# A change to a kernel

A Trainium2 kernel in raw Bass. Each change is traced through the code before it is run; then its result is given, and at the end why.

## The inputs

From the reference program:

~~~python
D_MODEL = 1024
BATCH = 1
SEQ = 1024
DEPTH = 1
MIX_WIDTH = D_MODEL
HEAD_GROUP_DIM = 64
MLA_HEADS = 8
MLA_NOPE_DIM = 64
MLA_ROPE_DIM = 32
MLA_V_DIM = HEAD_GROUP_DIM
MLA_Q_RANK = 256
MLA_KV_RANK = 128
ROPE_THETA = 10000.0
Q_BLOCK = 128
HYENA_CHANNELS = MIX_WIDTH - MLA_HEADS * MLA_V_DIM
HYENA_GROUPS = HYENA_CHANNELS // HEAD_GROUP_DIM
HYENA_ORDER = 2
SHORT_CONV = 3
FILTER_BANDS = 16
FILTER_EMB = 2 * FILTER_BANDS + 1
FILTER_HIDDEN = 64
DECAY_TARGET = 1e-2
FAST_DECAY_PCT = 0.3
SLOW_DECAY_PCT = 1.5
MAX_DECAY = math.log(DECAY_TARGET) / FAST_DECAY_PCT
MIN_DECAY = math.log(DECAY_TARGET) / SLOW_DECAY_PCT
N_GROUPS = MLA_HEADS + HYENA_GROUPS
IN_COLS = MLA_Q_RANK + MLA_KV_RANK + MLA_ROPE_DIM + (HYENA_ORDER + 1) * HYENA_CHANNELS
IN_SPLITS = (MLA_Q_RANK, MLA_Q_RANK + MLA_KV_RANK, MLA_Q_RANK + MLA_KV_RANK + MLA_ROPE_DIM)
FFN_HIDDEN = 2816
FFN_RES = 0.5
EPS = 1e-6
kernel_name = 'hymba_mla_hyena_macaron'
~~~

The reference program's inputs, by name, type and shape:

~~~text
x: float32 [1, 1024, 1024]
ffn1_norm_g: float32 [1, 1024]
ffn1_w_gate: float32 [1, 1024, 2816]
ffn1_w_up: float32 [1, 1024, 2816]
ffn1_w_down: float32 [1, 2816, 1024]
mix_norm_g: float32 [1, 1024]
w_in: float32 [1, 1024, 1952]
q_norm_g: float32 [1, 256]
w_uq: float32 [1, 256, 768]
kv_norm_g: float32 [1, 128]
w_ukv: float32 [1, 128, 1024]
hyena_conv_w: float32 [1, 3, 1536]
hyena_conv_b: float32 [1, 1536]
filt_w1: float32 [1, 33, 64]
filt_b1: float32 [1, 64]
filt_w2: float32 [1, 64, 64]
filt_b2: float32 [1, 64]
filt_w3: float32 [1, 64, 2048]
filt_freq: float32 [1, 64]
hyena_d: float32 [1, 2, 512]
head_norm_g: float32 [1, 1024]
w_out: float32 [1, 1024, 1024]
ffn2_norm_g: float32 [1, 1024]
ffn2_w_gate: float32 [1, 1024, 2816]
ffn2_w_up: float32 [1, 1024, 2816]
ffn2_w_down: float32 [1, 2816, 1024]
final_norm_g: float32 [1024]
~~~

## The kernel

This version passes the check below. Parts that the changes do not touch are left out, as marked.

~~~python
import math
from contextlib import ExitStack
import numpy as np
import concourse.bass as bass
import concourse.mybir as mybir
F32 = mybir.dt.float32
F32R = mybir.dt.float32r
ACT = mybir.ActivationFunctionType
ALU = mybir.AluOpType
AXX = mybir.AxisListType.X
P = 128
SEQ = 1024
D = 1024
KT = D // P
TT = SEQ // P
HALF = 512
FFN = 2816
EPS = 1e-6
Q_RANK, KV_RANK, ROPE = 256, 128, 32
HEADS, NOPE, VD = 8, 64, 64
QK = NOPE + ROPE
C = 512
HID = 64
# ... lines 24 to 28 left out
ds = bass.ds
# ... lines 30 to 34 left out
    hi = ((bits + 0x7FF + ((bits >> 12) & 1)) & 0xFFFFF000).astype(np.uint32).view(np.float32)
# ... lines 36 to 59 left out
    lo, hi = math.log(1e-2) / 1.5, math.log(1e-2) / 0.3
# ... lines 61 to 69 left out
class Chip:
    def __init__(self, nc, ctx):
        self.nc, self.sems = nc, []
        self.small_at = -(-nc.sbuf_base // 64) * 64
        self.small_end = self.small_at + 3072
        self.main = self.small_end
        self.ps = ctx.enter_context(nc.psum_tensor("ps", [P, 8 * HALF], F32))
    def at(self, name, kb, shape, dtype=F32):
        return self.nc.alloc_sbuf_tensor_at(name, shape, dtype, offset=self.main + int(kb * 1024))
# ... lines 79 to 86 left out
    def sem(self, name):
        self.sems.append(self.nc.alloc_semaphore(name=name))
        return self.sems[-1]
# ... lines 90 to 93 left out
    def bank(self, n, rows=P, cols=HALF):
        return self.ps[0:rows, n * HALF:n * HALF + cols]
    def pair(self, n, rows=P):
        return self.ps[0:rows, n * 2 * HALF:(n + 1) * 2 * HALF]
def three_pass(nc, outs, w_hi, w_lo, x_hi, x_lo, start, stop):
    for n, out in enumerate(outs):
        nc.tensor.matmul(out, w_hi, x_hi[n], start=start, stop=False)
        nc.tensor.matmul(out, w_hi, x_lo[n], start=False, stop=False)
    for n, out in enumerate(outs):
        last = nc.tensor.matmul(out, w_lo, x_hi[n], start=False, stop=stop)
    return last
def halves(x, k):
    return [x[:, k, 0:HALF], x[:, k, HALF:2 * HALF]]
class FeatureSplit:
    ADDED = KT - 2
    def __init__(self, chip, tag, src, gain, hi, lo, squares_kb, slots, root_kb, pair):
        self.nc, self.chip, self.src, self.gain, self.hi, self.lo, self.pair = chip.nc, chip, src, gain, hi, lo, pair
        self.slots = slots
        self.squares = chip.at(f"{tag}_squares", squares_kb, [P, slots, SEQ])
        self.rstd = chip.at(f"{tag}_rstd", root_kb, [P, SEQ])
        self.hi_ready, self.lo_ready = chip.sem(f"{tag}_hi_ready"), chip.sem(f"{tag}_lo_ready")
        self.squared, self.pair_added = chip.sem(f"{tag}_squared"), chip.sem(f"{tag}_pair_added")
        self.summed = chip.sem(f"{tag}_summed")
        self.rooted, self.rstd_ready = chip.sem(f"{tag}_rooted"), chip.sem(f"{tag}_rstd_ready")
    def scalar(self, act, k, src_ready, count):
        act.wait_ge(src_ready, count)
        self.round(act, k)
        self.square(act, k, src_ready, count)
    def round(self, act, k):
        self.nc.scalar.activation(self.hi[:, k, :], self.src[:, k, :], ACT.Copy,
                                  scale=self.gain[:, k:k + 1]).then_inc(self.hi_ready, 1)
    def square(self, act, k, src_ready, count):
        act.wait_ge(src_ready, count)
        if k >= self.slots:
            act.wait_ge(self.summed, (k - self.slots) // 2 + 1)
        self.nc.scalar.activation(self.squares[:, k % self.slots, :], self.src[:, k, :], ACT.Square).then_inc(self.squared, 1)
    def vector(self, dve, k):
        dve.wait_ge(self.hi_ready, k + 1)
        self.nc.vector.scalar_tensor_tensor(out=self.lo[:, k, :], in0=self.src[:, k, :], scalar=self.gain[:, k:k + 1],
                                            in1=self.hi[:, k, :].bitcast(F32), op0=ALU.mult,
                                            op1=ALU.subtract).then_inc(self.lo_ready, 1)
    def gpsimd(self, pool):
        for k in range(0, self.ADDED, 2):
            pool.wait_ge(self.squared, k + 2)
            a, b = self.squares[:, k % self.slots, :], self.squares[:, k % self.slots + 1, :]
            self.nc.gpsimd.tensor_tensor(a, a, b, ALU.add).then_inc(self.pair_added, 1)
    def tensor(self, pe, k):
        if k < self.ADDED:
            pe.wait_ge(self.pair_added, k // 2 + 1)
        else:
            pe.wait_ge(self.squared, k + 1)
        for n in range(2):
            last = self.nc.tensor.matmul(self.chip.bank(2 * self.pair + n), self.chip.ones[:, :],
                                         self.squares[:, k % self.slots, n * HALF:(n + 1) * HALF],
                                         start=(k == 0), stop=(k == KT - 1))
        last.then_inc(self.summed, 1)
    def root_of_mean(self, act):
        act.wait_ge(self.summed, KT // 2 + 1)
        self.nc.scalar.activation(self.rstd[:, :], self.chip.pair(self.pair), ACT.Sqrt, bias=self.chip.eps[:, 0:1],
                                  scale=1.0 / D).then_inc(self.rooted, 1)
    def invert(self, dve):
# ... lines 155 to 212 stand in the diff
    feat = chip.at("f_feat", 40, [EMB, SEQ])
    arg = chip.at("f_arg", 44, [HID, SEQ])
    turn = chip.at("f_turn", 48, [HID, SEQ])
    h1 = chip.at("f_h1", 52, [HID, SEQ])
# ... lines 217 to 236 left out
    hi_ready, lo_ready, absed, mag_ready, mag_summed = (s("f_hi_ready"), s("f_lo_ready"), s("f_absed"),
# ... lines 238 to 242 left out
    chip.spec_stored = spec_stored
# ... lines 244 to 262 left out
    with nc.Block() as block:
# ... lines 264 to 427 left out
        def _(dve):
# ... lines 429 to 448 left out
            for o in range(2):
                def mix(i, slot, o=o):
# ... lines 451 to 456 left out
                    done = nc.vector.tensor_tensor(mixd[slot][:, :, :], chip.pair(slot).rearrange("p (m c) -> p m c", m=2),
# ... lines 458 to 469 left out
                def low(i, slot, o=o):
                    dve.wait_ge(mixed, TT * o + i + 1)
                    dve.wait_ge(hi_ready, TT * o + i + 1)
                    nc.vector.tensor_tensor(at_tile(tap_lo, i), mixd[slot][:, :, :], at_tile(tap_hi, i).bitcast(F32),
                                            ALU.subtract).then_inc(lo_ready, 1)
# ... lines 475 to 521 left out
    def __init__(self, chip, tag, w_gate, w_up, w_down, xT, norm, kb):
        self.chip, self.nc, self.xT, self.norm = chip, chip.nc, xT, norm
        self.w_in = (w_gate, w_up)
        self.w_down = w_down
        self.wgu = [[[chip.at(f"{tag}_w{m}{s}{hl}", kb["wgu"] + 16 * s + 8 * m + 4 * hl, [P, KT, P], F32R) for hl in range(2)]
                     for m in range(2)] for s in range(2)]
        self.wd = [chip.at(f"{tag}_wd{hl}", kb["wd"] + 8 * hl, [P, 2, D], F32R) for hl in range(2)]
        self.gu_raw = [chip.at(f"{tag}_gu_raw{m}", kb["gu_raw"][m], [P, KT, 2 * P]) for m in range(2)]
        self.d_raw = chip.at(f"{tag}_d_raw", kb["d_raw"], [P, 2, D])
        self.h = [[chip.at(f"{tag}_h{g}{hl}", kb["h"] + 16 * g + 8 * hl, [P, 2, SEQ], F32R) for hl in range(2)]
                  for g in range(2)]
        self.h_whole = [chip.at(f"{tag}_h_whole{g}", kb["h"] + 16 * g + 8, [P, 2, SEQ]) for g in range(2)]
        self.gu_loaded, self.d_loaded = chip.sem(f"{tag}_gu_loaded"), chip.sem(f"{tag}_d_loaded")
        self.gu_hi, self.gu_ready = chip.sem(f"{tag}_gu_hi"), chip.sem(f"{tag}_gu_ready")
        self.d_hi, self.d_ready = chip.sem(f"{tag}_d_hi"), chip.sem(f"{tag}_d_ready")
        self.gate_done, self.up_done = chip.sem(f"{tag}_gate_done"), chip.sem(f"{tag}_up_done")
        self.gate_scaled, self.silu_done = chip.sem(f"{tag}_gate_scaled"), chip.sem(f"{tag}_silu_done")
        self.silu_scaled, self.h_made = chip.sem(f"{tag}_silu_scaled"), chip.sem(f"{tag}_h_made")
        self.h_hi, self.h_ready = chip.sem(f"{tag}_h_hi"), chip.sem(f"{tag}_h_ready")
        self.d_done, self.y_added = chip.sem(f"{tag}_d_done"), chip.sem(f"{tag}_y_added")
    def load_gu(self, sp, g, which=(0, 1)):
# ... lines 543 to 548 left out
    def round_gu(self, act, g, s, which=(0, 1)):
# ... lines 550 to 556 left out
    def rest_gu(self, dve, g, s, which=(0, 1)):
# ... lines 558 to 569 left out
    def run(self, split_here, after=None):
        nc, chip, STEPS, norm = self.nc, self.chip, self.STEPS, self.norm
# ... lines 572 to 759 left out
class ColumnWeights:
    def __init__(self, chip, tag, weights, raw_kb, split_kb):
        self.chip, self.nc, self.weights = chip, chip.nc, weights
        self.raw = [chip.at(f"{tag}_raw{s}", raw_kb + 4 * s, [P, KT, P]) for s in range(2)]
        self.split = [[chip.at(f"{tag}_split{s}{hl}", split_kb + 8 * s + 4 * hl, [P, KT, P], F32R) for hl in range(2)]
                      for s in range(2)]
        self.loaded = [chip.sem(f"{tag}_loaded{s}") for s in range(2)]
        self.hi, self.ready, self.used = chip.sem(f"{tag}_hi"), chip.sem(f"{tag}_ready"), chip.sem(f"{tag}_used")
    def load(self, sp, n, slot, col, cols=P):
        sp.dma_start(self.raw[slot][:, :, 0:cols],
                     self.weights.rearrange("(k p) c -> p k c", p=P)[:, :, ds(col, cols)]).then_inc(self.loaded[slot], 16)
    def round(self, act, n, slot, cols=P):
# ... lines 772 to 775 left out
    def rest(self, dve, n, slot, cols=P):
# ... lines 777 to 779 left out
    def product(self, pe, n, slot, outs, x_hi, x_lo, done, cols=P):
        pe.wait_ge(self.ready, n + 1)
        for k in range(KT):
            last = three_pass(self.nc, outs, self.split[slot][0][:, k, 0:cols], self.split[slot][1][:, k, 0:cols],
                              halves(x_hi, k), halves(x_lo, k), k == 0, k == KT - 1)
        last.then_inc(self.used, 1)
HEAD_TILES = 4
HY_TILES = 3 * C // P
class MixerInput:
    def __init__(self, norm, weights):
        self.norm, self.weights = norm, weights
def mixer_in_block(chip, xT, residual, w, norm, cq, ckv, kr, v_hi, v_lo, gates, conv_w, conv_b, hyena):
    nc = chip.nc
    x_hi, x_lo, rstd = norm.hi, norm.lo, norm.rstd
    spilled = chip.sem("m_spilled")
    padded = [chip.at(f"m_padded{s}", 144 + 4.25 * s, [P, SEQ + 2]) for s in range(2)]
    conv = [chip.at(f"m_conv{s}", 184 + 4 * s, [P, SEQ]) for s in range(2)]
# ... lines 797 to 802 stand in the diff
    def col(n):
        return n * P if n < 3 else Q_RANK + KV_RANK
    with nc.Block() as block:
        @block.sync
        def _(sp):
            sp.dma_start(residual, xT[:]).then_inc(spilled, 16)
            hyena.load_table(sp, 0)
            for n in range(2, HEAD_TILES):
                sp.wait_ge(w.ready, n - 1)
                w.load(sp, n, n % 2, col(n), ROPE if n == 3 else P)
# ... lines 813 to 818 left out
        def _(pe):
            for n in range(HEAD_TILES):
                cols = ROPE if n == 3 else P
                if n >= 2:
                    pe.wait_ge(evacuated, n - 1)
                elif n == 1:
                    pe.wait_ge(norm.rooted, 1)
                w.product(pe, n, n % 2, [chip.bank(2 * (n % 2), cols), chip.bank(2 * (n % 2) + 1, cols)],
                          x_hi, x_lo, None, cols)
            def product(j, slot):
                pe.wait_ge(evacuated, HY0 + j - 1)
                w.product(pe, HY0 + j, slot, [chip.bank(2 * slot), chip.bank(2 * slot + 1)], x_hi, x_lo, None)
            def turn(j, slot):
                pe.wait_ge(conv_step, 3 * (j + 1))
                if not isinstance(j, int) or j >= 2:
                    pe.wait_ge(settled, j - 1)
                for i in range(TT):
                    start = (i // 4) + 2 * P * (i % 4)
                    at = (2 + slot) * 2 * HALF + i * P
                    last = nc.tensor.transpose(chip.ps[:, at:at + P], conv[slot][:, start:start + 2 * P - 1:2],
# ... lines 839 to 847 stand in the diff
                product(j + 1, 1)
                turn(j, 0)
            turn(HY_TILES - 1, 1)
        @block.scalar
        def _(act):
# ... lines 853 to 858 stand in the diff
            def round_v(j, slot):
                act.wait_ge(turned, j + 1)
                nc.scalar.activation(v_hi[:, :, j * P:(j + 1) * P], chip.pair(2 + slot).rearrange("p (i c) -> p i c", i=TT),
# ... lines 862 to 867 stand in the diff
                w.round(act, HY0 + j + 1, 1)
                w.round(act, HY0 + j + 2, 0)
            w.round(act, N - 1, 1)
        @block.vector
        def _(dve):
# ... lines 873 to 875 left out
            norm.invert(dve)
            for n in range(HEAD_TILES):
# ... lines 878 to 880 left out
                if n == 3:
                    dve.wait_ge(kr_copied, 1)
                    nc.vector.tensor_tensor(kr[NOPE:QK, :], kr[NOPE:QK, :], rstd[NOPE:QK, :],
                                            ALU.mult).then_inc(evacuated, 1)
                else:
                    dst = (cq[:, 0, :], cq[:, 1, :], ckv[:, 0, :])[n]
# ... lines 887 to 907 left out
            def v_low(j, slot):
                dve.wait_ge(v_rounded, j + 1)
                nc.vector.tensor_tensor(v_lo[:, :, ds(j * P, P)], tokens(slot),
                                        v_hi[:, :, ds(j * P, P)].bitcast(F32), ALU.subtract).then_inc(settled, 1)
            def gate(j, slot, dst):
                dve.wait_ge(turned, j + 1)
                nc.vector.tensor_copy(dst, tokens(slot)).then_inc(settled, 1)
            def step(group, k, slot):
# ... lines 916 to 920 left out
                if group == 0:
                    v_low(j, slot)
                else:
# ... lines 924 to 931 stand in the diff
            for k in range(C // P):
                step(2, k, k % 2)
class Hyena:
# ... lines 935 to 939 left out
    def __init__(self, chip, dram):
        self.chip, self.nc, self.dram = chip, chip.nc, dram
        self.table = [chip.at(f"y_table{k}", kb, [P, TT // 2, 2, 2, P], F32R) for k, kb in enumerate((192, 144, 152))]
        self.table_loaded = [chip.sem(f"y_table_loaded{k}") for k in range(self.SLOTS)]
    def load_table(self, sp, n):
        kind, a, b = self.ORDER[n % self.UNITS]
        row = (a * (2 if kind == "f" else WT) + b) * P
        src = self.dram["fwd" if kind == "f" else "inv"]
        sp.dma_start(self.table[n % self.SLOTS][:].bitcast(F32), src[row:row + P, :]).then_inc(
            self.table_loaded[n % self.SLOTS], 16)
    def run(self, v_hi, v_lo, gates):
        chip, nc, dram, UNITS, STEPS = self.chip, self.nc, self.dram, self.UNITS, self.STEPS
# ... lines 952 to 1111 left out
def attention_block(chip, dram, cq, ckv, kr, attn):
    nc = chip.nc
    cq_hi, cq_lo = (chip.at(f"a_cq{h}", 8 * h, [P, 2, SEQ], F32R) for h in range(2))
    ckv_hi, ckv_lo = (chip.at(f"a_ckv{h}", 16 + 4 * h, [P, 1, SEQ], F32R) for h in range(2))
    v_all = chip.at("a_v_all", 24, [P, TT, HEADS * VD])
    v_head = [[chip.at(f"a_v{k}{h}", 40 + 4.5 * k + 2.25 * h, [P, TT, VD + 1], F32R) for h in range(2)] for k in range(2)]
    q_head = [[chip.at(f"a_q{k}{h}", 49 + 8 * k + 4 * h, [QK, SEQ], F32R) for h in range(2)] for k in range(2)]
    k_head = [[chip.at(f"a_k{k}{h}", 65 + 8 * k + 4 * h, [QK, SEQ], F32R) for h in range(2)] for k in range(2)]
    q_row = chip.at("a_q_row", 81, [QK, SEQ])
    swapped = chip.at("a_swapped", 85, [QK, SEQ])
    probs = [chip.at(f"a_probs{k}", 89 + 4 * k, [P, SEQ]) for k in range(2)]
    wq_raw = [chip.at(f"a_wq_raw{k}", 97 + 0.75 * k, [P, 2, QK]) for k in range(2)]
    wk_raw = [chip.at(f"a_wk_raw{k}", 98.5 + 0.25 * k, [P, NOPE]) for k in range(2)]
    wq = [[chip.at(f"a_wq{k}{h}", 99 + 1.5 * k + 0.75 * h, [P, 2, QK], F32R) for h in range(2)] for k in range(2)]
    wk = [[chip.at(f"a_wk{k}{h}", 102 + 0.5 * k + 0.25 * h, [P, NOPE], F32R) for h in range(2)] for k in range(2)]
    wv_raw = chip.at("a_wv_raw", 103, [P, HEADS * VD])
    wv = [chip.at(f"a_wv{h}", 105 + 2 * h, [P, HEADS * VD], F32R) for h in range(2)]
    out_t = [chip.at(f"a_out_t{k}", 109 + k, [VD + 1, 2 * P]) for k in range(2)]
# ... lines 1130 to 1144 stand in the diff
    q_out, k_out = s("a_q_out"), s("a_k_out")
    q_rowed, q_swapped, q_roped = s("a_q_rowed"), s("a_q_swapped"), s("a_q_roped")
    q_hi, q_ready, k_hi, k_ready, v_hi, v_ready = (s("a_q_hi"), s("a_q_ready"), s("a_k_hi"), s("a_k_ready"),
                                                   s("a_v_hi"), s("a_v_ready"))
# ... lines 1149 to 1153 left out
    R = slice(NOPE, QK)
    SCALE = QK ** -0.5
    T_Q, T_K = 1, 3
    def peeled(eng, step):
        step(0, 0)
        with by_two(eng, 1, HEADS - 1) as h:
            step(h, 1)
            step(h + 1, 0)
        step(HEADS - 1, 1)
    def is_last(h):
# ... lines 1164 to 1189 stand in the diff
                if not (isinstance(h, int) and h >= HEADS - 2):
                    sp.wait_ge(w_ready, 2 * (h + 1))
                    load(h + 2, slot)
                if not is_last(h):
# ... lines 1194 to 1196 left out
                step(h, 1)
                step(h + 1, 0)
            for h in range(HEADS - 3, HEADS):
# ... lines 1200 to 1216 stand in the diff
                    last = three_pass(nc, [chip.bank(2 * pair, QK), chip.bank(2 * pair + 1, QK)], wq[slot][0][:, k, :],
                                      wq[slot][1][:, k, :], halves(cq_hi, k), halves(cq_lo, k), k == 0, k == 1)
                last.then_inc(q_out, 1)
            def project_k(h, slot, pair):
                pe.wait_ge(w_ready, 2 * h + 2)
                three_pass(nc, [chip.bank(2 * pair, NOPE), chip.bank(2 * pair + 1, NOPE)], wk[slot][0][:, :],
                           wk[slot][1][:, :], halves(ckv_hi, 0), halves(ckv_lo, 0), True, True).then_inc(k_out, 1)
            def score(h, t, slot, pair):
                if is_first(h) and t == 0:
# ... lines 1226 to 1230 left out
                tok = slice(start, start + 2 * P - 1, 2)
# ... lines 1232 to 1235 left out
            def turn(h, t):
                g = TT * h + t
                pe.wait_ge(exped, g + 1)
                for half in range(2):
                    if not (is_first(h) and t == 0):
                        pe.wait_ge(pt_ready, 2 * g + half - 1)
                    for kt in range(4):
                        last = nc.tensor.transpose(chip.bank(4 + half)[:, kt * P:(kt + 1) * P],
                                                   probs[t % 2][:, (4 * half + kt) * P:(4 * half + kt + 1) * P],
                                                   chip.ident[:, :])
                    last.then_inc(turned, 1)
            def weigh(h, b, half, slot):
                blk = 4 * h + b
                if half == 0:
# ... lines 1250 to 1252 left out
                    if b == 0:
                        pe.wait_ge(v_ready, h + 1)
                    if not (is_first(h) and b < 2):
                        pe.wait_ge(out_stored, blk - 1)
                bank = chip.bank(6 + b % 2, VD + 1, 2 * P)
                for kt in range(4 * half, 4 * half + 4):
                    last = three_pass(nc, [bank], v_head[slot][0][:, kt, :], v_head[slot][1][:, kt, :],
# ... lines 1260 to 1262 left out
            def turn_out(h, b):
                pe.wait_ge(out_copied, 4 * h + b + 1)
                for u in range(2):
                    at = (6 + b % 2) * HALF + 2 * P + (VD + 2) * u
# ... lines 1267 to 1274 stand in the diff
                for t in range(TT):
                    last_head = is_last(h)
                    if t < TT - 1 or not last_head:
                        nxt = (h, t + 1, slot) if t < TT - 1 else (h + 1, 0, 1 - slot)
                        if t + 1 == 1:
                            if is_first(h):
# ... lines 1281 to 1283 left out
                        elif t == T_Q + 1 and not last_head:
# ... lines 1285 to 1308 left out
        def _(pool):
            for k in range(2):
                nc.gpsimd.memset(v_head[k][0][:, :, VD:VD + 1].bitcast(F32), 1.0).then_inc(ones_set, 1)
# ... lines 1312 to 1347 stand in the diff
                    act.wait_ge(k_out, h)
                nc.scalar.activation(wq[slot][0][:, :, :], wq_raw[slot][:, :, :], ACT.Copy).then_inc(w_hi, 1)
                nc.scalar.activation(wk[slot][0][:, :], wk_raw[slot][:, :], ACT.Copy).then_inc(w_hi, 1)
            def take_q(h, pair):
                act.wait_ge(q_out, h + 1)
                if not is_first(h):
                    act.wait_ge(q_ready, h)
                nc.scalar.activation(q_row[:, :], chip.pair(pair, QK), ACT.Copy, scale=SCALE).then_inc(q_rowed, 1)
            def round_k(h, slot, pair):
# ... lines 1357 to 1359 left out
                nc.scalar.activation(k_head[slot][0][0:NOPE, :], chip.pair(pair, NOPE), ACT.Copy).then_inc(k_hi, 1)
            def round_v(h, slot):
                if not (isinstance(h, int) and h < 2):
                    act.wait_ge(weighted, 4 * (h - 1))
                nc.scalar.activation(v_head[slot][0][:, :, 0:VD], v_all[:, :, ds(h * VD, VD)], ACT.Copy).then_inc(v_hi, 1)
# ... lines 1365 to 1367 left out
            def exponent(h, t):
# ... lines 1369 to 1373 left out
                nc.scalar.activation(probs[t % 2][:, :], chip.pair(pair), ACT.Exp,
                                     bias=chip.negmax[:, t % 2:t % 2 + 1]).then_inc(exped, 1)
            def round_pt(h, t):
# ... lines 1377 to 1380 left out
                for half in range(2):
                    act.wait_ge(turned, 2 * g + half + 1)
                    nc.scalar.activation(pt[b % 2][0][:, 4 * half:4 * half + 4, u * P:(u + 1) * P],
                                         chip.bank(4 + half).rearrange("p (k q) -> p k q", k=4), ACT.Copy).then_inc(pt_hi, 1)
            def copy_out(h, b):
                blk = 4 * h + b
                act.wait_ge(weighted, blk + 1)
                if not (is_first(h) and b < 2):
                    act.wait_ge(out_turned, blk - 1)
                nc.scalar.activation(out_t[b % 2][:, :], chip.bank(6 + b % 2, VD + 1, 2 * P), ACT.Copy).then_inc(out_copied, 1)
            def store_out(h, b):
                act.wait_ge(out_turned, 4 * h + b + 1)
                at = (6 + b % 2) * HALF + 2 * P
                src = chip.ps[:, at:at + 2 * (VD + 2)].rearrange("p (u d) -> p u d", u=2)[:, :, 0:VD + 1]
# ... lines 1395 to 1402 stand in the diff
            def step(h, slot):
                more = not is_last(h)
                for t in range(TT):
                    if more and t == T_Q:
                        take_q(h + 1, 0)
                    elif more and t == T_K:
# ... lines 1409 to 1422 left out
                    if more:
                        if t == 0:
                            round_w(h + 1, 1 - slot)
                        elif t == 4:
                            round_v(h + 1, 1 - slot)
                        elif t == 5:
                            round_q(h + 1, 1 - slot)
            peeled(act, step)
            copy_out(HEADS - 1, 3)
            store_out(HEADS - 1, 2)
# ... lines 1433 to 1440 stand in the diff
            dve.wait_ge(k_swapped, 32)
            nc.vector.tensor_tensor(kr[R, :], kr[R, :], cos_row[R, :], ALU.mult).then_inc(k_rope_step, 1)
            nc.vector.tensor_tensor(swapped[R, :], swapped[R, :], sin_row[R, :], ALU.mult).then_inc(k_rope_step, 1)
            dve.wait_ge(k_rope_step, 2)
            nc.vector.tensor_tensor(kr[R, :], kr[R, :], swapped[R, :], ALU.add).then_inc(k_rope_step, 1)
            dve.wait_ge(k_rope_step, 3)
            for k in range(2):
# ... lines 1448 to 1460 stand in the diff
                                        k_head[slot][0][0:NOPE, :].bitcast(F32), ALU.subtract).then_inc(k_ready, 1)
            def rest_q(h, slot):
                dve.wait_ge(q_hi, h + 1)
                nc.vector.tensor_tensor(q_head[slot][1][:, :], q_row[:, :], q_head[slot][0][:, :].bitcast(F32),
                                        ALU.subtract).then_inc(q_ready, 1)
            def row_max(h, t):
                g = TT * h + t
                c = slice(t % 2, t % 2 + 1)
                dve.wait_ge(scored, g + 1)
                if not (is_first(h) and t < 2):
# ... lines 1471 to 1473 left out
                nc.vector.tensor_scalar(chip.negmax[:, c], chip.rowmax[:, c], -1.0, None, ALU.mult).then_inc(negmax, 1)
            def rest_pt(h, t):
                g = TT * h + t
                b, u = t // 2, t % 2
                for half in range(2):
                    dve.wait_ge(pt_hi, 2 * g + half + 1)
# ... lines 1480 to 1487 stand in the diff
                more = not is_last(h)
                for t in range(TT):
                    if t < TT - 1:
                        row_max(h, t + 1)
                    elif more:
# ... lines 1493 to 1501 left out
def mixer_out_block(chip, dram, w, attn, hyena, xT, norm, ffn):
    nc = chip.nc
    CT = D // P
    mix_hi = chip.at("o_mix_hi", 32, [P, CT, SEQ], F32R)
    mix_lo = chip.at("o_mix_lo", 64, [P, CT, SEQ], F32R)
    squares = [chip.at(f"o_squares{k}", 128 + 4 * k, [P, TT, 2, VD]) for k in range(2)]
# ... lines 1508 to 1511 left out
    x_loaded, weight_squared, squared, power_ready, rooted = (s("o_x_loaded"), s("o_weight_squared"), s("o_squared"),
                                                              s("o_power_ready"), s("o_rooted"))
    summed, inverted, normed_ready = s("o_summed"), s("o_inverted"), s("o_normed_ready")
# ... lines 1515 to 1519 left out
    with nc.Block() as block:
# ... lines 1521 to 1534 left out
        def _(pe):
            def turn(ct):
                pe.wait_ge(normed_ready, ct + 1)
                for r in range(2):
                    n = 2 * ct + r
                    if n >= 4:
                        pe.wait_ge(mix_ready, n - 3)
                    for tt in range(TT // 2):
                        last = nc.tensor.transpose(chip.bank(4 + n % 4)[:, tt * P:(tt + 1) * P],
                                                   normed[ct % 2][:, r * (TT // 2) + tt, :, :].rearrange("p h d -> p (h d)"),
                                                   chip.ident[:, :])
                    last.then_inc(turned, 1)
# ... lines 1547 to 1565 left out
        def _(act):
            def square(ct):
                if ct >= 2:
                    act.wait_ge(power_ready, ct - 1)
                nc.scalar.activation(squares[ct % 2][:, :, :, :], heads(ct), ACT.Square).then_inc(squared, 1)
# ... lines 1571 to 1652 left out
    gain = chip.at("e_gain", 32, [P, D])
    junk = chip.at("e_junk", 36, [P, D])
    y = [chip.at(f"e_y{k}", 40 + 4 * k, [P, D]) for k in range(2)]
    total, root = chip.e_total, chip.e_root
    s = chip.sem
    gain_loaded, turned, squared, rooted, scaled = (s("e_gain_loaded"), s("e_turned"), s("e_squared"), s("e_rooted"),
                                                    s("e_scaled"))
    rstd_ready, stored = s("e_rstd_ready"), [s("e_stored0"), s("e_stored1")]
# ... lines 1661 to 1702 left out
        chip = Chip(nc, ctx)
        chip.ident = chip.small("ident", [P, P])
        chip.ones = chip.small("ones", [P, P])
        chip.eps = chip.small("eps", [P, 1])
        gains = {}
        for name, tiles in (("ffn1_norm_g", KT), ("mix_norm_g", KT), ("ffn2_norm_g", KT), ("q_norm_g", 2),
                            ("kv_norm_g", 1), ("head_norm_g", KT)):
            gains[name] = chip.small(f"g_{name}", [P, tiles])
        chip.q_gain, chip.kv_gain, chip.head_gain = gains["q_norm_g"], gains["kv_norm_g"], gains["head_norm_g"]
        conv_w = chip.small("conv_w", [P, 3, HY_TILES])
        conv_b = chip.small("conv_b", [P, HY_TILES])
        chip.fw1 = chip.at("f_w1", 204, [EMB, HID])
        chip.fw2 = chip.at("f_w2", 204.25, [HID, HID])
        chip.fcol = chip.small("fcol", [HID, 3])
        chip.negmax = chip.small("negmax", [P, 2])
        chip.rowmax = chip.small("rowmax", [P, 2])
        chip.o_power = chip.small("o_power", [P, KT, 2 * TT])
        chip.o_rstd = chip.at("o_rstd", 201, [P, KT, 2 * TT])
        chip.o_weight2 = chip.at("o_weight2", 202, [P, TT, HEADS])
        chip.e_total = chip.small("e_total", [P, TT])
        chip.e_root = chip.small("e_root", [P, TT])
        chip.consts_ready = chip.sem("consts_ready")
# ... lines 1725 to 1747 left out
        cq = chip.at("cq", 128, [P, 2, SEQ])
        ckv = chip.at("ckv", 136, [P, 1, SEQ])
        kr = chip.at("kr", 140, [QK, SEQ])
# ... lines 1751 to 1771 left out
def kernel(**inputs):
# ... lines 1773 to 1775 left out
    arrays, dram = {}, {}
    for name in INPUTS:
# ... lines 1778 to 1782 left out
        dram[name] = nc.dram_tensor(f"in_{name}", a.shape, F32, kind="ExternalInput").ap()
    out = nc.dram_tensor("out_y", (SEQ, D), F32, kind="ExternalOutput")
    dram["out"] = out.ap()
    dram["residual"] = nc.dram_tensor("residual", (P, KT * SEQ), F32, kind="Internal").ap()
    dram["spectra"] = nc.dram_tensor("spectra", (2 * WT * P, 4 * C), F32, kind="Internal").ap()
# ... lines 1788 to 1790 left out
        dram[name] = nc.inline_tensor(a, name=f"c_{name}").ap()
# ... lines 1792 to 1794 left out
~~~

## The check

Each version is built for the chip and then run in the instruction-level simulator with its race detector on. The run must end, and the outputs must be finite and agree with the reference within bounds. A version can fail by a data race, a semaphore race, a deadlock, NaN or inf, wrong values, a read of memory that it has not written, or a refusal by the build. The simulator fills memory that was never written with NaN and refuses most reads of bytes that still belong to an earlier tile.

## Change 1, to the kernel above

~~~diff
--- before.py
+++ after.py
@@ -155,58 +155,35 @@
         dve.wait_ge(self.rooted, 1)
         self.nc.vector.reciprocal(self.rstd[:, :], self.rstd[:, :]).then_inc(self.rstd_ready, 1)
         dve.wait_ge(self.rstd_ready, 1)
-class FeatureNorm:
-    def __init__(self, chip, tag, src, tiles, gain, hi, lo, squares, root, scaled, pair=0):
+class LatentNorm:
+    def __init__(self, chip, tag, src, tiles, gain, squares, root, pair):
         self.nc, self.chip, self.src, self.tiles, self.gain = chip.nc, chip, src, tiles, gain
-        self.hi, self.lo, self.squares, self.root, self.scaled, self.pair = hi, lo, squares, root, scaled, pair
-        self.squared = chip.sem(f"{tag}_squared")
-        self.summed = chip.sem(f"{tag}_summed")
-        self.rooted = chip.sem(f"{tag}_rooted")
-        self.rstd_ready = chip.sem(f"{tag}_rstd_ready")
-        self.y_scaled = chip.sem(f"{tag}_y_scaled")
-        self.hi_ready = chip.sem(f"{tag}_hi_ready")
-        self.lo_ready = chip.sem(f"{tag}_lo_ready")
-    def scalar(self, act, src_ready=None):
-        nc = self.nc
-        for k in range(self.tiles):
-            if src_ready is not None:
-                act.wait_ge(src_ready, k + 1)
-            if k >= 2:
-                act.wait_ge(self.summed, k - 1)
-            nc.scalar.activation(self.squares[:, k % 2, :], self.src[:, k, :], ACT.Square).then_inc(self.squared, 1)
-        act.wait_ge(self.summed, self.tiles)
-        nc.scalar.activation(self.root[:, :], self.chip.pair(self.pair), ACT.Sqrt, bias=self.chip.eps[:, 0:1],
-                             scale=1.0 / (self.tiles * P)).then_inc(self.rooted, 1)
-        for k in range(self.tiles):
-            act.wait_ge(self.y_scaled, k + 1)
-            nc.scalar.activation(self.hi[:, k, :], self.scaled[:, k % 2, :], ACT.Copy).then_inc(self.hi_ready, 1)
-    def tensor(self, pe):
-        nc = self.nc
+        self.squares, self.root, self.pair = squares, root, pair
+        self.squared, self.summed, self.rooted = (chip.sem(f"{tag}_squared"), chip.sem(f"{tag}_summed"),
+                                                  chip.sem(f"{tag}_rooted"))
+        self.inverted, self.scaled = chip.sem(f"{tag}_inverted"), chip.sem(f"{tag}_scaled")
+    def square(self, act, k):
+        self.nc.scalar.activation(self.squares[:, k, :], self.src[:, k, :], ACT.Square).then_inc(self.squared, 1)
+    def sum(self, pe):
         for k in range(self.tiles):
             pe.wait_ge(self.squared, k + 1)
             for n in range(2):
-                last = nc.tensor.matmul(self.chip.bank(2 * self.pair + n), self.chip.ones[:, :],
-                                        self.squares[:, k % 2, n * HALF:(n + 1) * HALF],
-                                        start=(k == 0), stop=(k == self.tiles - 1))
-            last.then_inc(self.summed, 1)
-    def vector(self, dve):
-        nc = self.nc
+                last = self.nc.tensor.matmul(self.chip.bank(2 * self.pair + n), self.chip.ones[:, :],
+                                             self.squares[:, k, n * HALF:(n + 1) * HALF],
+                                             start=(k == 0), stop=(k == self.tiles - 1))
+        last.then_inc(self.summed, 1)
+    def root_of_mean(self, act):
+        act.wait_ge(self.summed, 1)
+        self.nc.scalar.activation(self.root[:, :], self.chip.pair(self.pair), ACT.Sqrt, bias=self.chip.eps[:, 0:1],
+                                  scale=1.0 / (self.tiles * P)).then_inc(self.rooted, 1)
+    def invert(self, dve):
         dve.wait_ge(self.rooted, 1)
-        nc.vector.reciprocal(self.root[:, :], self.root[:, :]).then_inc(self.rstd_ready, 1)
-        dve.wait_ge(self.rstd_ready, 1)
-        def low(k):
-            dve.wait_ge(self.hi_ready, k + 1)
-            nc.vector.tensor_tensor(self.lo[:, k, :], self.scaled[:, k % 2, :], self.hi[:, k, :].bitcast(F32),
-                                    ALU.subtract).then_inc(self.lo_ready, 1)
+        self.nc.vector.reciprocal(self.root[:, :], self.root[:, :]).then_inc(self.inverted, 1)
+    def scale(self, dve):
+        dve.wait_ge(self.inverted, 1)
         for k in range(self.tiles):
-            if k >= 2:
-                dve.wait_ge(self.lo_ready, k - 1)
-            nc.vector.scalar_tensor_tensor(out=self.scaled[:, k % 2, :], in0=self.src[:, k, :],
-                                           scalar=self.gain[:, k:k + 1], in1=self.root[:, :],
-                                           op0=ALU.mult, op1=ALU.mult).then_inc(self.y_scaled, 1)
-            if k >= 1:
-                low(k - 1)
-        low(self.tiles - 1)
+            self.nc.vector.scalar_tensor_tensor(out=self.src[:, k, :], in0=self.src[:, k, :], scalar=self.gain[:, k:k + 1],
+                                                in1=self.root[:, :], op0=ALU.mult, op1=ALU.mult).then_inc(self.scaled, 1)
 def filters_block(chip, dram, xT, norm, ffn, columns):
     nc = chip.nc
     x_in = [chip.at(f"x_in{k}", kb, [P, D]) for k, kb in enumerate((32, 36, 56, 60))]
@@ -797,6 +774,10 @@
     s = chip.sem
     evacuated, pads, conv_step = s("m_evacuated"), s("m_pads"), s("m_conv_step")
     kr_copied = s("m_kr_copied")
+    latent_squares = chip.at("m_latent_squares", 112, [P, 2, SEQ])
+    q_norm = LatentNorm(chip, "mq", cq, Q_RANK // P, chip.q_gain, latent_squares, chip.at("m_q_root", 120, [P, SEQ]), 2)
+    kv_norm = LatentNorm(chip, "mkv", ckv, KV_RANK // P, chip.kv_gain, latent_squares,
+                         chip.at("m_kv_root", 124, [P, SEQ]), 3)
     turned, v_rounded, settled = s("m_turned"), s("m_v_rounded"), s("m_settled")
     HY0 = HEAD_TILES
     N = HEAD_TILES + HY_TILES
@@ -839,9 +820,16 @@
                                                chip.ident[:, :])
                 last.then_inc(turned, 1)
             product(0, 0)
-            for j in range(1, 4):
-                product(j, j % 2)
-                turn(j - 1, (j - 1) % 2)
+            q_norm.sum(pe)
+            product(1, 1)
+            kv_norm.sum(pe)
+            pe.wait_ge(q_norm.rooted, 1)
+            turn(0, 0)
+            product(2, 0)
+            pe.wait_ge(kv_norm.rooted, 1)
+            turn(1, 1)
+            product(3, 1)
+            turn(2, 0)
             with by_two(pe, 4, HY_TILES) as j:
                 product(j, 0)
                 turn(j - 1, 1)
@@ -853,6 +841,9 @@
             norm.root_of_mean(act)
             for n in range(1, HEAD_TILES):
                 w.round(act, n + 1, (n + 1) % 2, ROPE if n + 1 == 3 else P)
+                if n >= 2:
+                    act.wait_ge(evacuated, n - 1)
+                    q_norm.square(act, n - 2)
             act.wait_ge(w.used, HEAD_TILES)
             nc.scalar.activation(kr[NOPE:QK, :], chip.pair(1, ROPE), ACT.Copy).then_inc(kr_copied, 1)
             act.wait_ge(spilled, 16)
@@ -862,6 +853,11 @@
                                      ACT.Copy).then_inc(v_rounded, 1)
             for j in range(C // P + 2):
                 w.round(act, HY0 + j + 1, 1 - j % 2)
+                if j == 0:
+                    q_norm.root_of_mean(act)
+                    kv_norm.square(act, 0)
+                elif j == 1:
+                    kv_norm.root_of_mean(act)
                 if 1 <= j <= C // P:
                     round_v(j - 1, (j - 1) % 2)
             with by_two(act, C // P + 2, HY_TILES - 2) as j:
@@ -924,8 +920,10 @@
                     gate(j, slot, gates[group - 1][:, :, ds(k * P, P)])
             w.rest(dve, HY0 + 1, 1)
             convolve(0, 0)
+            latents = (q_norm.invert, q_norm.scale, kv_norm.invert, kv_norm.scale)
             for k in range(C // P):
                 step(0, k, k % 2)
+                latents[k](dve)
             with by_two(dve, 0, C // P) as k:
                 step(1, k, 0)
                 step(1, k + 1, 1)
@@ -1130,15 +1128,10 @@
     pt = [[chip.at(f"a_pt{k}{h}", 144 + 16 * k + 8 * h, [P, TT, 2 * P], F32R) for h in range(2)] for k in range(2)]
     cos_row = chip.at("a_cos_row", 176, [QK, SEQ])
     sin_row = chip.at("a_sin_row", 180, [QK, SEQ])
-    squares, root, scaled = (chip.at("a_squares", 144, [P, 2, SEQ]), chip.at("a_root", 152, [P, SEQ]),
-                             chip.at("a_scaled", 156, [P, 2, SEQ]))
-    squares2, root2, scaled2 = (chip.at("a_squares2", 164, [P, 2, SEQ]), chip.at("a_root2", 172, [P, SEQ]),
-                                chip.at("a_scaled2", 89, [P, 2, SEQ]))
-    q_norm = FeatureNorm(chip, "aq", cq, Q_RANK // P, chip.q_gain, cq_hi, cq_lo, squares, root, scaled, 0)
-    kv_norm = FeatureNorm(chip, "akv", ckv, KV_RANK // P, chip.kv_gain, ckv_hi, ckv_lo, squares2, root2, scaled2, 1)
     s = chip.sem
     ropes_loaded, wv_loaded, k_swapped = s("a_ropes_loaded"), s("a_wv_loaded"), s("a_k_swapped")
     w_loaded = [s(f"a_w_loaded{k}") for k in range(2)]
+    latent_hi, latent_ready = s("a_latent_hi"), s("a_latent_ready")
     wv_hi, wv_ready, v_out, v_stored = s("a_wv_hi"), s("a_wv_ready"), s("a_v_out"), s("a_v_stored")
     k_rope_step, rope_hi, rope_ready, ones_set = (s("a_k_rope_step"), s("a_rope_hi"), s("a_rope_ready"), s("a_ones_set"))
     w_hi, w_ready = s("a_w_hi"), s("a_w_ready")
@@ -1164,26 +1157,35 @@
         return isinstance(h, int) and h == HEADS - 1
     def is_first(h):
         return isinstance(h, int) and h == 0
+    latents = [((cq_hi[:, k, :], cq_lo[:, k, :]), cq[:, k, :]) for k in range(2)]
+    latents.append(((ckv_hi[:, 0, :], ckv_lo[:, 0, :]), ckv[:, 0, :]))
+    def rotate_q(eng, ops, h):
+        eng.wait_ge(q_swapped, 32 * (h + 1))
+        ops.tensor_tensor(q_row[R, :], q_row[R, :], cos_row[R, :], ALU.mult).then_inc(q_roped, 1)
+        eng.wait_ge(q_roped, 3 * h + 1)
+        ops.tensor_tensor(swapped[R, :], swapped[R, :], sin_row[R, :], ALU.mult).then_inc(q_roped, 1)
+        eng.wait_ge(q_roped, 3 * h + 2)
+        ops.tensor_tensor(q_row[R, :], q_row[R, :], swapped[R, :], ALU.add).then_inc(q_roped, 1)
     with nc.Block() as block:
         @block.sync
         def _(sp):
+            def load(h, slot):
+                sp.dma_start(wq_raw[slot][:], dram["w_uq"].rearrange("(k p) c -> p k c", p=P)[:, :, ds(h * QK, QK)]
+                             ).then_inc(w_loaded[slot], 16)
+                sp.dma_start(wk_raw[slot][:], dram["w_ukv"][:, ds(h * 2 * VD, NOPE)]).then_inc(w_loaded[slot], 16)
+            load(0, 0)
             sp.dma_start(swapped[NOPE:NOPE + 16, :], kr[NOPE + 16:QK, :]).then_inc(k_swapped, 16)
             sp.dma_start(swapped[NOPE + 16:QK, :], kr[NOPE:NOPE + 16, :]).then_inc(k_swapped, 16)
             sp.dma_start(cos_row[R, :], dram["rope"][0:ROPE, :]).then_inc(ropes_loaded, 16)
             sp.dma_start(sin_row[R, :], dram["rope"][ROPE:2 * ROPE, :]).then_inc(ropes_loaded, 16)
             w_ukv = dram["w_ukv"].rearrange("k (h t d) -> k h t d", h=HEADS, t=2)
             sp.dma_start(wv_raw[:, :].rearrange("p (h d) -> p h d", h=HEADS), w_ukv[:, :, 1, :]).then_inc(wv_loaded, 16)
-            def load(h, slot):
-                sp.dma_start(wq_raw[slot][:], dram["w_uq"].rearrange("(k p) c -> p k c", p=P)[:, :, ds(h * QK, QK)]
-                             ).then_inc(w_loaded[slot], 16)
-                sp.dma_start(wk_raw[slot][:], dram["w_ukv"][:, ds(h * 2 * VD, NOPE)]).then_inc(w_loaded[slot], 16)
             def swap(h):
                 sp.wait_ge(q_rowed, h + 1)
                 if is_first(h):
                     sp.wait_ge(k_rope_step, 3)
                 sp.dma_start(swapped[NOPE:NOPE + 16, :], q_row[NOPE + 16:QK, :]).then_inc(q_swapped, 16)
                 sp.dma_start(swapped[NOPE + 16:QK, :], q_row[NOPE:NOPE + 16, :]).then_inc(q_swapped, 16)
-            load(0, 0)
             load(1, 1)
             swap(0)
             def step(h, slot):
@@ -1200,17 +1202,14 @@
                 step(h, h % 2)
         @block.tensor
         def _(pe):
-            q_norm.tensor(pe)
-            kv_norm.tensor(pe)
-            pe.wait_ge(wv_ready, 1)
-            pe.wait_ge(kv_norm.lo_ready, 1)
-            for i in range(TT):
-                if i >= 4:
-                    pe.wait_ge(v_stored, i - 3)
-                tok = slice(i * P, (i + 1) * P)
-                three_pass(nc, [chip.bank(4 + i % 4)], ckv_hi[:, 0, tok], ckv_lo[:, 0, tok], [wv[0][:, :]], [wv[1][:, :]],
-                           True, True).then_inc(v_out, 1)
-            pe.wait_ge(q_norm.lo_ready, 2)
+            def project_v():
+                pe.wait_ge(wv_ready, 1)
+                for i in range(TT):
+                    if i >= 4:
+                        pe.wait_ge(v_stored, i - 3)
+                    tok = slice(i * P, (i + 1) * P)
+                    three_pass(nc, [chip.bank(4 + i % 4)], ckv_hi[:, 0, tok], ckv_lo[:, 0, tok], [wv[0][:, :]],
+                               [wv[1][:, :]], True, True).then_inc(v_out, 1)
             def project_q(h, slot, pair):
                 pe.wait_ge(w_ready, 2 * h + 1)
                 for k in range(2):
@@ -1267,8 +1266,11 @@
                     last = nc.tensor.transpose(chip.ps[:, at:at + VD + 1], out_t[b % 2][:, u * P:(u + 1) * P],
                                                chip.ident[0:VD + 1, 0:VD + 1])
                 last.then_inc(out_turned, 1)
+            pe.wait_ge(latent_ready, 2)
             project_q(0, 0, 1)
+            pe.wait_ge(latent_ready, 3)
             project_k(0, 0, 0)
+            project_v()
             pe.wait_ge(q_rowed, 1)
             score(0, 0, 0, 1)
             def step(h, slot):
@@ -1312,36 +1314,21 @@
                 nc.gpsimd.memset(v_head[k][1][:, :, VD:VD + 1].bitcast(F32), 0.0).then_inc(ones_set, 1)
             pool.wait_ge(ones_set, 4)
             pool.wait_ge(ropes_loaded, 32)
-            def rotate_q(h):
-                if not is_first(h):
-                    pool.wait_ge(v_ready, h)
-                pool.wait_ge(q_swapped, 32 * (h + 1))
-                nc.gpsimd.tensor_tensor(q_row[R, :], q_row[R, :], cos_row[R, :], ALU.mult).then_inc(q_roped, 1)
-                pool.wait_ge(q_roped, 3 * h + 1)
-                nc.gpsimd.tensor_tensor(swapped[R, :], swapped[R, :], sin_row[R, :], ALU.mult).then_inc(q_roped, 1)
-                pool.wait_ge(q_roped, 3 * h + 2)
-                nc.gpsimd.tensor_tensor(q_row[R, :], q_row[R, :], swapped[R, :], ALU.add).then_inc(q_roped, 1)
             def rest_v(h, slot):
                 pool.wait_ge(q_roped, 3 * h + 3)
                 pool.wait_ge(v_hi, h + 1)
                 nc.gpsimd.tensor_tensor(v_head[slot][1][:, :, 0:VD], v_all[:, :, ds(h * VD, VD)],
                                         v_head[slot][0][:, :, 0:VD].bitcast(F32), ALU.subtract).then_inc(v_ready, 1)
             def step(h, slot):
-                rotate_q(h)
+                if not is_first(h):
+                    pool.wait_ge(v_ready, h)
+                    rotate_q(pool, nc.gpsimd, h)
                 rest_v(h, slot)
             peeled(pool, step)
         @block.scalar
         def _(act):
-            q_norm.scalar(act)
-            kv_norm.scalar(act)
-            act.wait_ge(wv_loaded, 16)
-            nc.scalar.activation(wv[0][:, :], wv_raw[:, :], ACT.Copy).then_inc(wv_hi, 1)
-            act.wait_ge(k_rope_step, 3)
-            for k in range(2):
-                nc.scalar.activation(k_head[k][0][R, :], kr[R, :], ACT.Copy).then_inc(rope_hi, 1)
-            for i in range(TT):
-                act.wait_ge(v_out, i + 1)
-                nc.scalar.activation(v_all[:, i, :], chip.bank(4 + i % 4), ACT.Copy).then_inc(v_stored, 1)
+            for dst, src in latents:
+                nc.scalar.activation(dst[0], src, ACT.Copy).then_inc(latent_hi, 1)
             def round_w(h, slot):
                 act.wait_ge(w_loaded[slot], 16 * (h - slot) + 32)
                 if not is_first(h):
@@ -1395,8 +1382,16 @@
                 dst = attn[:, 2 * b:2 * b + 2, ds(h, 1), 0:VD + 1].rearrange("p u h d -> p u (h d)")
                 nc.scalar.activation(dst, src, ACT.Copy).then_inc(out_stored, 1)
             round_w(0, 0)
+            act.wait_ge(wv_loaded, 16)
+            nc.scalar.activation(wv[0][:, :], wv_raw[:, :], ACT.Copy).then_inc(wv_hi, 1)
             take_q(0, 1)
             round_k(0, 0, 0)
+            act.wait_ge(k_rope_step, 3)
+            for k in range(2):
+                nc.scalar.activation(k_head[k][0][R, :], kr[R, :], ACT.Copy).then_inc(rope_hi, 1)
+            for i in range(TT):
+                act.wait_ge(v_out, i + 1)
+                nc.scalar.activation(v_all[:, i, :], chip.bank(4 + i % 4), ACT.Copy).then_inc(v_stored, 1)
             round_v(0, 0)
             round_q(0, 0)
             exponent(0, 0)
@@ -1433,8 +1428,17 @@
             store_out(HEADS - 1, 3)
         @block.vector
         def _(dve):
-            q_norm.vector(dve)
-            kv_norm.vector(dve)
+            for n, (dst, src) in enumerate(latents):
+                dve.wait_ge(latent_hi, n + 1)
+                nc.vector.tensor_tensor(dst[1], src, dst[0].bitcast(F32), ALU.subtract).then_inc(latent_ready, 1)
+            def rest_w(h, slot):
+                dve.wait_ge(w_hi, 2 * h + 1)
+                nc.vector.tensor_tensor(wq[slot][1][:, :, :], wq_raw[slot][:, :, :], wq[slot][0][:, :, :].bitcast(F32),
+                                        ALU.subtract).then_inc(w_ready, 1)
+                dve.wait_ge(w_hi, 2 * h + 2)
+                nc.vector.tensor_tensor(wk[slot][1][:, :], wk_raw[slot][:, :], wk[slot][0][:, :].bitcast(F32),
+                                        ALU.subtract).then_inc(w_ready, 1)
+            rest_w(0, 0)
             dve.wait_ge(wv_hi, 1)
             nc.vector.tensor_tensor(wv[1][:, :], wv_raw[:, :], wv[0][:, :].bitcast(F32), ALU.subtract).then_inc(wv_ready, 1)
             dve.wait_ge(ropes_loaded, 32)
@@ -1448,13 +1452,6 @@
                 dve.wait_ge(rope_hi, k + 1)
                 nc.vector.tensor_tensor(k_head[k][1][R, :], kr[R, :], k_head[k][0][R, :].bitcast(F32),
                                         ALU.subtract).then_inc(rope_ready, 1)
-            def rest_w(h, slot):
-                dve.wait_ge(w_hi, 2 * h + 1)
-                nc.vector.tensor_tensor(wq[slot][1][:, :, :], wq_raw[slot][:, :, :], wq[slot][0][:, :, :].bitcast(F32),
-                                        ALU.subtract).then_inc(w_ready, 1)
-                dve.wait_ge(w_hi, 2 * h + 2)
-                nc.vector.tensor_tensor(wk[slot][1][:, :], wk_raw[slot][:, :], wk[slot][0][:, :].bitcast(F32),
-                                        ALU.subtract).then_inc(w_ready, 1)
             def rest_k(h, slot, pair):
                 dve.wait_ge(k_hi, h + 1)
                 nc.vector.tensor_tensor(k_head[slot][1][0:NOPE, :], chip.pair(pair, NOPE),
@@ -1480,8 +1477,8 @@
                     view = [pt[b % 2][k][:, 4 * half:4 * half + 4, u * P:(u + 1) * P] for k in range(2)]
                     nc.vector.tensor_tensor(view[1], chip.bank(4 + half).rearrange("p (k q) -> p k q", k=4),
                                             view[0].bitcast(F32), ALU.subtract).then_inc(pt_ready, 1)
-            rest_w(0, 0)
             rest_k(0, 0, 0)
+            rotate_q(dve, nc.vector, 0)
             rest_q(0, 0)
             row_max(0, 0)
             def step(h, slot):
~~~

### Trace

1. Hunks, in order.
 - `FeatureNorm` becomes `LatentNorm`: it works in place on `src`, has five semaphores, and no hi/lo outputs.
 - `mixer_in_block` allocates `m_latent_squares` at 112–120 KiB, `m_q_root` at 120–124 and `m_kv_root` at 124–128. It uses PSUM pairs 2 and 3.
 - The mixer's PE stream unrolls j=0..3 around `q_norm.sum` and `kv_norm.sum`.
 - The mixer's ACT adds squares at n=2 and 3, and roots at j=0 and 1.
 - The mixer's DVE adds one `latents[k]` call after each `step(0,k,..)`.
 - In attention the old norms go. `latent_hi` and `latent_ready` are added, `rotate_q` is shared, `load(0,0)` is issued first, `project_v` follows `project_k`, ACT's wv/rope/v_all work moves after `round_w`/`round_k`, and DVE takes `rest_w(0,0)` early and the rotation of head 0.

2. Squares of cq. ACT at n=2 runs round 3, then `act.wait_ge(evacuated, 1)` and squares cq tile 0. At n=3 it runs round 4, waits for evacuated 2 and squares tile 1. DVE increments `evacuated` once per head tile, in order n=0,1,2,3. Can ACT stall a round that DVE needs? Tiles 0 and 1 need weights 0 and 1, already rounded by this point, and PE's n=2 product needs evacuated 1. The head loop's lines 878–880 are left out; if DVE prepares weight n+1 or n+2 there, the rounds through 3 are issued before the first new wait and round 4 before the second. No cycle appears in the printed lines.

3. Sum on PE. `product(0,0)` first waits evacuated 4+0-1=3. `q_norm.sum` then waits squared 1 and 2, writes banks 4 and 5 with start at k=0 and stop at k=1, and increments `summed` on its last matmul. ACT at j=0 issues round 5, waits `summed` 1, roots banks 4–5, then squares ckv. Is ckv written by then? ACT has no direct evacuated 3 wait, but `summed` carries it: PE waited for 3 before the sum. The ckv square overwrites squares slot 0, which q's matmuls read. The same `summed` wait covers that, as matmuls complete in program order.

4. `product(1,1)` needs weight 5, from ACT's round 5 (issued before the q root) and DVE's `w.rest(dve, HY0 + 1, 1)`. `kv_norm.sum` needs squared 1, issued by ACT after the q root; the q sum is already behind PE. At j=1 ACT runs round 6, whose slot 0 is released by `product(0,0)`, then roots kv. PE then waits q rooted, turns 0, runs product 2, waits kv rooted and turns 1. Round 7 comes at j=2 after `round_v(0,0)`, which needs `turned` 1, already issued. Every edge points backwards, so this circle does not close.

5. PSUM. `turn(j,slot)` writes banks 4–5 for slot 0 and 6–7 for slot 1. ACT's reads of pairs 2 and 3 are completed by `pe.wait_ge(q_norm.rooted, 1)` and the kv twin before turns 0 and 1. Products stay in banks 0–3. The Trainium skill's PSUM page makes two engines in one bank and quadrant an error; these two waits keep them apart.

6. DVE. k=0 inverts q after `rooted`; k=1 scales both tiles after `inverted`; k=2 inverts kv; k=3 scales it. Before `latents[0]`, `v_low(0)` needs `v_rounded` 1, which ACT gives after the kv root; that depends on no later DVE work. Scaling overwrites cq after ACT squared it: squared → summed → rooted → DVE orders this. `out` equals `in0` element for element, all SBUF, with the scalar `[P,1]` fp32: legal.

7. Space 112–128. The placement of `gates`, `v_hi`, the norm and the weights is in left-out lines. Of the printed tiles, padded ends at 152.5 KiB, conv is 184–192, cq starts at 128, and none touches 112–128. If gates lay there, they are first written in step group 1 or 2, after DVE has finished group 0's scales, and PE's and ACT's uses precede `rooted`. No collision can be shown.

8. Attention start. ACT makes three latents, DVE subtracts each after `latent_hi` n+1. PE waits `latent_ready` 2 for q (both cq tiles) and 3 for k. The source is the normalised cq from an earlier block. `round_w(0,0)` waits `w_loaded` 32, and DVE's `rest_w(0,0)` now comes before wv, so w_ready 1 and 2 come without needing wv. ACT rounds wv before `take_q`, so `wv_ready` is reachable too.

9. Order by hand. PE: q (banks 2–3), k (banks 0–1), then eight v products in banks 4–7. ACT: `take_q(0,1)`, `round_k`, waits `k_rope_step` 3, two rope rounds, eight v stores. DVE: wv rest, k rope, rope rests, `rest_k`, rotation, `rest_q`. Product i=4 needs v_stored 1; ACT reaches the stores after k_rope_step 3, which needs DMAs, DVE and the latent, weight and wv rounds that ACT issues before that wait. SP's swap needs q_rowed 1 and k_rope_step 3. Rotation needs q_swapped 32, and `round_q` needs the rotation. Nothing loops.

10. q_roped now has two incrementers. DVE makes 1..3. Pool's `rest_v(0)` waits 3 before any Pool increment; at h=1 Pool waits 4 after its own. No wait can be met by the wrong engine. `cos_row` and `sin_row` are covered on DVE by its own `ropes_loaded` 32 wait, operands all start at partition 64, and each dependent op waits on `q_roped`. `rest_q` reads q_row after `q_hi`; the rounding wait that would tie this to rotation is in left-out lines.

11. Same-engine read on ACT: the last `v_all[:, 7, :]` store is now directly followed by `round_v(0,0)`, which reads head 0's columns of all eight tiles of `v_all` with no v_stored wait; h<2 skips its only wait. Before, two weight rounds, `take_q` and `round_k` stood between. PE waits v_stored only to 4, so stores 5–8 had no semaphore edge to that read earlier either. The skill's VectorE page measures stale same-engine reads on VectorE, plus a ScalarE accumulator output; it does not state this ScalarE tensor case, though one intervening op is said to cure the VectorE one. This remains open: a tracker that holds a write in flight for the next ACT instruction would report a race.

12. Semaphores: fourteen leave with the old class, twelve arrive. No wait names a removed one: the `lo_ready` waits of the norms went with the block.

13. Weighing: every cross-engine edge and PSUM reuse closes. The riskiest new access is `round_v(0,0)` straight after the v stores, resting on ACT's FIFO order rather than a wait. For the latent work itself, the riskiest is turn 0 onto banks 4–5, closed by `pe.wait_ge(q_norm.rooted, 1)`. The forecast is a pass, with a data race on `v_all` as the main alternative.

Verdict before the run: it passes the check (chance of passing: 66 in 100).

### Result

The version failed with a data race.

~~~text
RaceCondition: Single-core race (core 0)
READ(a_v_all_6045) without proper synchronization with prior op WRITE(a_v_all_6045) which is Activation instruction #267, but this READ is only synchronized with Activation instructions through #266.
Prior Instruction I-7615 : ACT Activation wait:S[a_v_out]>=5 out=[dt.float32@a_v_all_6045_set+2048:[[4096, 128], [1, 512]]] in=[dt.float32@ps_set+2048:[[4096, 128], [1, 512]], 0, 1, 0] func=ActivationFunctionType.Copy  update:S[a_v_stored]++1
Current Instruction I-7622 : ACT Activation out=[dt.float32r@a_v00_6046_set:[[520, 128], [65, 8], [1, 64]]] in=[dt.float32@a_v_all_6045_set:[[4096, 128], [512, 8], [1, 64]], 0, 1, 0] func=ActivationFunctionType.Copy  update:S[a_v_hi]++1
~~~

## Trying a fix

Step 11 found this: the READ, I-7622, is `round_v(0, 0)`; the prior WRITE, I-7615, Activation #267, is the `v_all` store for i=4. Synchronization reaches #266 because PE waits `v_stored` only to 4. The read needs all eight stores counted.

~~~diff
--- before.py
+++ after.py
@@ -1393,4 +1393,5 @@
                 act.wait_ge(v_out, i + 1)
                 nc.scalar.activation(v_all[:, i, :], chip.bank(4 + i % 4), ACT.Copy).then_inc(v_stored, 1)
+            act.wait_ge(v_stored, TT)
             round_v(0, 0)
             round_q(0, 0)
~~~

Each store increments `v_stored` once, so a wait for `TT`, 8, covers all of `v_all` before ACT reads it. Pool's `rest_v` inherits the order through `v_hi`. All eight stores are issued before the wait, and their products need at most `v_stored` 4, so no deadlock enters. No further increment can upset the count. The remaining risk is a later fault in attention that this race hid, such as one resting on left-out lines. Chance of passing: 88 in 100.

The patched version passed the check.

The run confirms that a wait for all eight `v_stored` increments ends the race and that the build and the simulator pass with it; the patched version was not run on a chip. It cures the fault and keeps the change whole. `round_v(0, 0)` reads every tile, so waiting for `TT` adds no needless order.

## Why change 1 failed

Queue order on one engine does not order a read after a write: the read needs a wait or an explicit drain that covers the write's completion. That queue order is not enough comes from the message. Before the change `round_w(0, 0)` followed the stores, and its `w_hi` led through DVE's `w_ready` and PE's `q_out` back to ACT in `take_q`. The change puts `round_w(0, 0)` and `take_q(0, 1)` ahead of the stores, so that chain no longer covers them. The Trainium skill's VectorE page measures stale reads in related cases; whether this read would be stale on a chip is not shown here.

The trace in hindsight. Step 11 found the place and the missing wait but misjudged them. It says "stores 5–8 had no semaphore edge to that read earlier either". That is false: the chain above, from `round_w` to the `q_out` wait in `take_q`, was that edge. Following it through the moved lines would have shown an edge that the change destroys.

The step counted the instructions standing between instead of the waits, then left the question open. Step 13 rested the read on "ACT's FIFO order rather than a wait" and forecast a pass, although the VectorE page that step 11 used warns that queue order does not make a same-engine read safe. Step 11's count of four covered stores was right.

A small slip in step 7: the second `padded` tile starts at 148.25 KiB and holds 1026 floats, so it ends near 152.26 KiB, not 152.5; nothing turned on it.

To carry over. When a change reorders work on one engine, check each same-engine read of what that engine just wrote for a wait that covers the last write, and trace whether the moved instructions carried a round trip through other engines that had been that wait.
